# A change to a kernel

A Trainium2 kernel in Tile for eight cores. Each change is traced through the code before it is run; then its result is given, and at the end why.

## The inputs

From the reference program:

~~~python
D_MODEL = 1024
BATCH = 1
SEQ = 2048
DEPTH = 1
GLA_HEADS = 4
GLA_WIDTH = 512
GLA_DV = GLA_WIDTH // GLA_HEADS
GLA_DK = GLA_DV // 2
GLA_KEY = GLA_HEADS * GLA_DK
GATE_RANK = 16
GATE_NORMALIZER = 16.0
GLA_CHUNK = 64
SG_GROUPS = 4
SG_WIDTH = 512
SG_CH = SG_WIDTH // SG_GROUPS
SG_CHUNK = 128
MIX_WIDTH = GLA_WIDTH + SG_WIDTH
D_FF = -(-8 * D_MODEL // (3 * 256)) * 256
NORM_EPS = 1e-5
W_Q = GLA_KEY
W_K = GLA_KEY
W_V = GLA_WIDTH
W_GLR = GATE_RANK
W_GOUT = GLA_WIDTH
W_SU = SG_WIDTH
W_SV = SG_WIDTH
IN_COLS = W_Q + W_K + W_V + W_GLR + W_GOUT + W_SU + W_SV
SPLITS = (W_Q,
          W_Q + W_K,
          W_Q + W_K + W_V,
          W_Q + W_K + W_V + W_GLR,
          W_Q + W_K + W_V + W_GLR + W_GOUT,
          W_Q + W_K + W_V + W_GLR + W_GOUT + W_SU)
kernel_name = "gla_sgu_parallel_hybrid_block"
_first_inputs = setup_float32
_narrow_inputs = setup_float32
~~~

The reference program's inputs, by name, type and shape, before any split over the cores:

~~~text
x: bfloat16 [1, 2048, 1024]
norm1_w: bfloat16 [1, 1024]
w_in: bfloat16 [1, 1024, 2576]
w_gate_up: bfloat16 [1, 16, 256]
b_gate_up: bfloat16 [1, 256]
gla_norm_w: bfloat16 [1, 128]
sg_ln_w: bfloat16 [1, 4, 128]
sg_ln_b: bfloat16 [1, 4, 128]
sg_w_s: bfloat16 [1, 4, 128, 128]
sg_b_s: bfloat16 [1, 4, 128]
w_out: bfloat16 [1, 1024, 1024]
norm2_w: bfloat16 [1, 1024]
w_ffn_gate: bfloat16 [1, 1024, 2816]
w_ffn_up: bfloat16 [1, 1024, 2816]
w_ffn_down: bfloat16 [1, 2816, 1024]
final_norm_w: bfloat16 [1024]
~~~

## The kernel

This version passes the check below.

~~~python
import numpy as np
import ml_dtypes
import concourse.bass as bass
import concourse.tile as tile
from concourse import libnrt, mybir
BF = mybir.dt.bfloat16
F32 = mybir.dt.float32
ACT = mybir.ActivationFunctionType
ALU = mybir.AluOpType
ENG = mybir.EngineType
GROUPS = [list(range(8))]
P = 128
KD = 8
T = 256
NT = 2
FF = 2816
NF = FF // P
EPS = 1e-5
def input_shard_spec():
    return {"x": (None, ("core_a", "core_b", "hbm"), None)}
def _bf(a):
    return np.ascontiguousarray(a.astype(ml_dtypes.bfloat16))
def kernel(tc, ins, outs):
    nc = tc.nc
    out = outs[0]
    x = ins["x"]
    w_in = ins["w_in"]
    w_out = ins["w_out"]
    w_g = ins["w_ffn_gate"]
    w_u = ins["w_ffn_up"]
    w_d = ins["w_ffn_down"]
    V, S, G, PE = nc.vector, nc.scalar, nc.gpsimd, nc.tensor
    ident_d = nc.inline_tensor(_bf(np.eye(P)), name="ident")
    jj, ii = np.meshgrid(np.arange(P), np.arange(P), indexing="ij")
    smask_d = nc.inline_tensor(_bf(jj <= ii), name="smask")
    rr, qq = np.meshgrid(np.arange(8), np.arange(8), indexing="ij")
    rank_d = nc.inline_tensor((qq < rr).astype(np.float32), name="rankmask")
    from contextlib import ExitStack
    with ExitStack() as es:
        cp = es.enter_context(tc.sbuf_pool(name="cst", bufs=1))
        wp = es.enter_context(tc.sbuf_pool(name="wts", bufs=1))
        ap = es.enter_context(tc.sbuf_pool(name="act", bufs=1))
        sp = es.enter_context(tc.sbuf_pool(name="scr", bufs=2))
        gl_cm = tc.sbuf_pool(name="gla", bufs=1)
        gl = gl_cm.__enter__()
        ps = es.enter_context(tc.psum_pool(name="ps", bufs=1))
        def psum(name, tag="mm", bufs=4, dtype=F32, cols=512):
            return ps.tile([P, cols], dtype, name=name, tag=tag, bufs=bufs)
        def route(arm):
            r = arm.logical % 8
            dst = libnrt.logical_to_physical_core_id(arm.logical - r, arm.node_id_4)
            pa = libnrt.PhysicalAddress.from_phys(dst)
            return r, pa, libnrt.get_dma_mask_from_physical(arm.pa.phys, dst)
        def arrivals(arm):
            base = arm.logical - arm.logical % 8
            dst = arm.pa.phys
            return sum(
                bin(libnrt.get_dma_mask_from_physical(libnrt.logical_to_physical_core_id(base + r, arm.node_id_4), dst)).count("1")
                for r in range(1, 8))
        es.enter_context(tc.manual_schedule(engines={ENG.PE, ENG.SP, ENG.DVE, ENG.Activation, ENG.Pool}))
        warm = cp.tile([P, 512], BF, name="warm")
        V.memset(warm[:], 0.0)
        S.preload_act_table_set("natural_log_exp_and_others")
        def small(eng, dst, src):
            eng.dma_start(out=dst, in_=src)
        x_sb = gl.tile([P, NT, 1024], BF, name="x_sb")
        veca = cp.tile([10, P], BF, name="veca")
        ident = cp.tile([P, P], BF, name="ident")
        wgu = cp.tile([16, 256], BF, name="wgu")
        nc.sync.dma_start(out=x_sb[:, 0, :], in_=x[0, 0:P, :])
        nc.sync.dma_start(out=x_sb[:, 1, :], in_=x[0, P:2 * P, :])
        small(nc.sync, veca[0:8, :], ins["norm1_w"][:, :].rearrange("o (k p) -> (o k) p", p=P))
        small(nc.scalar, ident[:], ident_d[:, :])
        small(nc.scalar, veca[8:10, :], ins["b_gate_up"][:, :].rearrange("o (k p) -> (o k) p", p=P))
        small(nc.scalar, wgu[:], ins["w_gate_up"][0, :, :])
        def win_load(t_, lo, n):
            return nc.sync.dma_start(out=t_, in_=w_in[0, :, lo:lo + n].rearrange("(k p) c -> p k c", p=P))
        def wtile(name, n, tag, bufs):
            return wp.tile([P, KD, n], BF, name=name, tag=tag, bufs=bufs)
        wglr = wtile("wglr", 16, "wglr", 1)
        win_load(wglr[:], 1024, 16)
        wqk = wtile("wqk", 512, "wA", 5)
        win_load(wqk[:, :, 256:512], 256, 256)
        wv = wtile("wv", 512, "wA", 5)
        win_load(wv[:], 512, 512)
        win_load(wqk[:, :, 0:256], 0, 256)
        wsv = wtile("wsv", 512, "wA", 5)
        win_load(wsv[:], 2064, 512)
        vecb = cp.tile([17, P], BF, name="vecb")
        smask = cp.tile([P, P], BF, name="smask")
        ws = cp.tile([P, 4, P], BF, name="ws")
        bs_row = cp.tile([1, 512], BF, name="bs_row")
        lnb_bc = cp.tile([P, 512], BF, name="lnb_bc")
        lnw_bc = cp.tile([P, 512], BF, name="lnw_bc")
        rmask = cp.tile([P, 8], F32, name="rmask")
        pid = nc.sync.partition_id()
        small(nc.sync, smask[:], smask_d[:, :])
        small(nc.sync, rmask[:], rank_d[bass.ds(pid, 1), :].broadcast_to([P, 8]))
        mhalf = cp.tile([P, 8], F32, name="mhalf")
        V.memset(mhalf[:], -0.5)
        ones_r = cp.tile([1, P], BF, name="ones_r")
        V.memset(ones_r[:], 1.0)
        ones_c = cp.tile([P, 1], BF, name="ones_c")
        V.memset(ones_c[:], 1.0)
        ones_f = cp.tile([P, P], F32, name="ones_f")
        V.memset(ones_f[:], 1.0)
        qz = gl.tile([P, 2, 2, T], BF, name="qz")
        V.memset(qz[:], 0.0)
        qgz = gl.tile([P, 2, 2, T], BF, name="qgz")
        V.memset(qgz[:], 0.0)
        def mean_eps(tmp, ss, n, scale):
            V.tensor_scalar(tmp[0:ss.shape[0], 0:n], ss, scale, EPS, ALU.mult, ALU.add)
        def rsq(dst, tmp, n):
            G.tensor_tensor(dst, tmp[0:dst.shape[0], 0:n], mhalf[0:dst.shape[0], 0:n], ALU.pow)
        def rstd_of(dst, ss, n, scale):
            tmp = sp.tile([P, 8], F32, name="ms", tag="ms")
            mean_eps(tmp, ss, n, scale)
            rsq(dst, tmp, n)
        def diags(cols):
            out_ = []
            for t in range(NT):
                dg = sp.tile([P, P], F32, name="dg", tag="dg")
                V.tensor_scalar(dg[:], ident[:], cols[:, t:t + 1], None, ALU.mult)
                out_.append(dg)
            return out_
        def row_mm(r_ps, dgs):
            for t in range(NT):
                PE.matmul(r_ps[:, t * P:(t + 1) * P], ones_f[:], dgs[t][:], start=True, stop=True, skip_group_check=True)
        def feat(dst_ps, w, src, c0, j):
            for k in range(KD):
                PE.matmul(dst_ps[:, j * T:(j + 1) * T], w[:, k, c0:c0 + P], src[:, k, :], start=(k == 0), stop=(k == KD - 1))
        def tok(dst_ps, w, src, t):
            for k in range(KD):
                PE.matmul(dst_ps[:], src[:, k, t * P:(t + 1) * P], w[:, k, :], start=(k == 0), stop=(k == KD - 1))
        wm_ps = psum("wm_ps")
        for i in range(5):
            PE.matmul(wm_ps[:], warm[:, 0:P], warm[:], start=True, stop=True)
        vT = cp.tile([P, 32], F32, name="vT")
        nT = ap.tile([P, KD, T], BF, name="nT", tag="nT", bufs=1)
        xT = gl.tile([P, KD, T], BF, name="xT")
        ss1 = cp.tile([P, NT], F32, name="ss1")
        rs1 = cp.tile([P, NT], F32, name="rs1")
        pts = []
        for t in range(NT):
            pt = ps.tile([P, KD, P], BF, name="xT_ps", tag="tr", bufs=2)
            for k in range(KD):
                PE.transpose(pt[:, k, :], x_sb[:, t, k * P:(k + 1) * P], ident[:])
            pts.append(pt)
            junk = sp.tile([P, 1024], BF, name="junk", tag="junk", bufs=1)
            S.activation(junk[:], x_sb[:, t, :], ACT.Square, accum_out=ss1[:, t:t + 1])
            if t == 0:
                va_ps = ps.tile([P, 1024], BF, name="va_ps", tag="mm", bufs=4)
                PE.transpose(va_ps[:, 0:10], veca[0:10, :], ident[0:10, 0:10])
                V.tensor_copy(vT[:, 0:10], va_ps[:, 0:10])
            else:
                rstd_of(rs1[:], ss1[:], 2, 1.0 / 1024)
            for hf in range(2):
                ksl = slice(hf * 4, hf * 4 + 4)
                V.tensor_tensor(nT[:, ksl, t * P:(t + 1) * P], pt[:, ksl, :],
                                vT[:, hf * 4:hf * 4 + 4].unsqueeze(2).broadcast_to([P, 4, P]), ALU.mult)
            if t == 1:
                for i in range(10):
                    PE.matmul(wm_ps[:, 0:P], warm[:, 0:P], warm[:, 0:P], start=True, stop=True)
        for t in range(NT):
            S.copy(xT[:, :, t * P:(t + 1) * P], pts[t][:])
        glr_ps = psum("glr_ps")
        for k in range(KD):
            PE.matmul(glr_ps[0:16, 0:T], wglr[:, k, :], nT[:, k, :], start=(k == 0), stop=(k == KD - 1))
        dg1 = diags(rs1)
        r1_ps = psum("r1_ps")
        row_mm(r1_ps, dg1)
        glr = gl.tile([16, T], BF, name="glr")
        R1 = gl.tile([P, T], F32, name="R1")
        V.tensor_copy(R1[0:16, :], r1_ps[0:16, 0:T])
        V.tensor_tensor(glr[:], glr_ps[0:16, 0:T], R1[0:16, :], ALU.mult)
        V.tensor_copy(R1[:], r1_ps[:, 0:T])
        k_ps = psum("k_ps")
        feat(k_ps, wqk, nT, 256, 0)
        gk = [psum("gk_ps", tag="o", bufs=2) for m in range(2)]
        for m in range(2):
            PE.matmul(gk[m][:, 0:T], wgu[:, m * P:(m + 1) * P], glr[:], start=True, stop=True)
        feat(k_ps, wqk, nT, 256 + P, 1)
        nTs = gl.tile([P, KD, T], BF, name="nTs")
        G.tensor_tensor(nTs[:], nT[:], R1[:].unsqueeze(1).broadcast_to([P, KD, T]), ALU.mult)
        R1b = R1[:].unsqueeze(1).broadcast_to([P, 2, T])
        za = gl.tile([P, 2, T], F32, name="za")
        zm = gl.tile([P, 2, T], F32, name="zm", tag="zm", bufs=1)
        B = gl.tile([P, 2, T], F32, name="B")
        bt = gl.tile([P, 3, 2], F32, name="bt")
        nbt = gl.tile([P, 2], F32, name="nbt")
        DD = gl.tile([P, 3, 2], F32, name="DD")
        ekt = gl.tile([P, 2, T], BF, name="ekt")
        ktot = gl.tile([P, 2, T], BF, name="ktot")
        k_sb = gl.tile([P, 2, T], BF, name="k_sb")
        v_sb = gl.tile([P, NT, 512], BF, name="v_sb")
        for m in range(2):
            S.activation(za[:, m, :], gk[m][:, 0:T], ACT.Abs, bias=vT[:, 8 + m:9 + m])
            S.activation(za[:, m, :], za[:, m, :], ACT.Exp, scale=-1.0)
            S.activation(za[:, m, :], za[:, m, :], ACT.Ln, bias=1.0)
            V.tensor_scalar(zm[:, m, :], gk[m][:, 0:T], vT[:, 8 + m:9 + m], 0.0, ALU.add, ALU.min)
        V.tensor_tensor(k_sb[:], k_ps[:].rearrange("p (m t) -> p m t", m=2), R1b, ALU.mult)
        for m in range(2):
            V.tensor_tensor_scan(B[:, m, :], zm[:, m, :], za[:, m, :], 0.0, ALU.add, ALU.subtract)
            V.tensor_scalar(bt[:, 0:3:2, m], B[:, m, P - 1:T:P], 1.0 / 16, None, ALU.mult)
            for t in range(NT):
                S.activation(ekt[:, m, t * P:(t + 1) * P], B[:, m, t * P:(t + 1) * P], ACT.Exp, scale=-1.0 / 16, bias=bt[:, 2 * t, m:m + 1])
        vps = []
        for t in range(NT):
            v_ps = psum("v_ps")
            tok(v_ps, wv, nT, t)
            vps.append(v_ps)
        V.tensor_scalar(v_sb[:, 0, :], vps[0][:], rs1[:, 0:1], None, ALU.mult)
        V.tensor_tensor(ktot[:, 0, :], k_sb[:, 0, :], ekt[:, 0, :], ALU.mult)
        V.tensor_tensor(bt[:, 1, :], bt[:, 2, :], bt[:, 0, :], ALU.subtract)
        S.activation(DD[:], bt[:], ACT.Exp)
        V.tensor_tensor(ktot[:, 1, :], k_sb[:, 1, :], ekt[:, 1, :], ALU.mult)
        V.tensor_scalar(nbt[:], bt[:, 0, :], -1.0, None, ALU.mult)
        V.tensor_scalar(v_sb[:, 1, :], vps[1][:], rs1[:, 1:2], None, ALU.mult)
        kT = gl.tile([P, NT, 256], BF, name="kT")
        kt_ps = ps.tile([P, NT, 256], BF, name="kt_ps", tag="tr", bufs=2)
        for m in range(2):
            for t in range(NT):
                PE.transpose(kt_ps[:, t, m * P:(m + 1) * P], ktot[:, m, t * P:(t + 1) * P], ident[:])
        V.tensor_copy(kT[:], kt_ps[:])
        ut = [psum("ut_ps") for t in range(NT)]
        for t in range(NT):
            for m in range(2):
                for h in range(2):
                    hd = m * 2 + h
                    PE.matmul(ut[t][h * 64:(h + 1) * 64, m * P:(m + 1) * P], kT[:, t, hd * 64:(hd + 1) * 64], v_sb[:, t, hd * P:(hd + 1) * P],
                              start=True, stop=True, skip_group_check=True)
        u0 = gl.tile([P, 256], F32, name="u0")
        V.tensor_copy(u0[:], ut[0][:, 0:256])
        usend = gl.tile([P, 256], BF, name="usend")
        for m in range(2):
            ucopy = V.scalar_tensor_tensor(usend[:, m * P:(m + 1) * P], u0[:, m * P:(m + 1) * P], DD[:, 1, m:m + 1], ut[1][:, m * P:(m + 1) * P], ALU.mult, ALU.add)
        dsend = gl.tile([P, 2], F32, name="dsend")
        V.tensor_copy(dsend[:], DD[:, 2, :])
        urecv = gl.tile([P, 8, 256], BF, name="urecv")
        drecv = gl.tile([P, 8, 2], F32, name="drecv")
        with tc.collective(replica_groups=GROUPS, shared_outs=[urecv[:], drecv[:]], sems=2) as cc:
            inc = cc.remote_dma_broadcast_einops(urecv[:], usend[:], remote_sem=cc.sems[1], repeat="R p f -> S p R f")
            inc2 = cc.remote_dma_broadcast_einops(drecv[:], dsend[:], remote_sem=cc.sems[0], repeat="R p f -> S p R f")
            cc.wait_inc(cc.sems[0], inc2, acquire=[drecv[:]])
            cc.wait_inc(cc.sems[1], inc, acquire=[urecv[:]])
        wsu = wtile("wsu", 512, "wA", 5)
        held = win_load(wsu[:], 1552, 512)
        tc.add_manual_dep(held.ins, ucopy.ins.name, mybir.DependencyInfo(mybir.DependencyClass.Sync, mybir.DependencyReason.DATA))
        small(nc.sync, lnw_bc[:], ins["sg_ln_w"][:, :, :].rearrange("o g c -> o (g c)").broadcast_to([P, 512]))
        small(nc.sync, lnb_bc[:], ins["sg_ln_b"][:, :, :].rearrange("o g c -> o (g c)").broadcast_to([P, 512]))
        small(nc.sync, vecb[0:8, :], ins["norm2_w"][:, :].rearrange("o (k p) -> (o k) p", p=P))
        small(nc.sync, vecb[8:9, :], ins["gla_norm_w"][:, :])
        small(nc.sync, vecb[9:17, :], ins["final_norm_w"][:].rearrange("(k p) -> k p", p=P))
        small(nc.sync, ws[:], ins["sg_w_s"][0, :, :, :].rearrange("g t s -> t g s"))
        small(nc.sync, bs_row[:], ins["sg_b_s"][:, :, :].rearrange("o g t -> o (g t)"))
        wgo = wtile("wgo", 512, "wA", 5)
        win_load(wgo[:], 1040, 512)
        wo = wp.tile([P, KD, 1024], BF, name="wo", tag="wo", bufs=1)
        for hf in (1, 0):
            nc.sync.dma_start(out=wo[:, hf * 4:hf * 4 + 4, :], in_=w_out[0, hf * 512:(hf + 1) * 512, :].rearrange("(k p) c -> p k c", p=P))
        fgroups = [(i * 512, 512) for i in range(5)] + [(2560, 256)]
        wgt, wut = [], []
        for gi, (lo, n) in enumerate(fgroups):
            for w, lst, nm in ((w_g, wgt, "wg"), (w_u, wut, "wu")):
                a = wtile(f"{nm}{gi}", 512, "wB", 6)[:, :, 0:n]
                nc.sync.dma_start(out=a, in_=w[0, :, lo:lo + n].rearrange("(k p) c -> p k c", p=P))
                lst.append(a)
        wdt = []
        for gi, (lo, n) in enumerate(fgroups):
            d = wp.tile([P, 4, 1024], BF, name=f"wd{gi}", tag="wA", bufs=5) if gi < 5 else wp.tile([P, KD, 1024], BF, name="wd5", tag="wo", bufs=1)
            nc.sync.dma_start(out=d[:, 0:n // P, :], in_=w_d[0, lo:lo + n, :].rearrange("(k p) c -> p k c", p=P))
            wdt.append(d)
        q_ps = psum("q_ps")
        for m in range(2):
            feat(q_ps, wqk, nT, m * P, m)
        Bl = gl.tile([P, 2, 4, 64], F32, name="Bl", tag="zm", bufs=1)
        B4 = B[:].rearrange("p m (c j) -> p m c j", j=64)
        V.tensor_copy(Bl[:, :, 0, :], B4[:, :, 0, :])
        for m in range(2):
            V.tensor_tensor(Bl[:, m, 1:4, :], B4[:, m, 1:4, :], B4[:, m, 0:3, 63:64].broadcast_to([P, 3, 64]), ALU.subtract)
        Bl2 = Bl[:].rearrange("p m c j -> p m (c j)")
        en = gl.tile([P, 2, T], BF, name="en")
        S.activation(en[:], Bl2, ACT.Exp, scale=-1.0 / 16)
        ep = gl.tile([P, 2, T], BF, name="ep")
        S.activation(ep[:], Bl2, ACT.Exp, scale=1.0 / 16)
        eg = gl.tile([P, 2, T], BF, name="eg")
        S.activation(eg[:, :, 0:P], B[:, :, 0:P], ACT.Exp, scale=1.0 / 16)
        for m in range(2):
            S.activation(eg[:, m, P:T], B[:, m, P:T], ACT.Exp, scale=1.0 / 16, bias=nbt[:, m:m + 1])
        q_sb = gl.tile([P, 2, T], BF, name="q_sb")
        V.scalar_tensor_tensor(q_sb[:], q_ps[:].rearrange("p (m t) -> p m t", m=2), 0.125, R1b, ALU.mult, ALU.mult)
        kinv = gl.tile([P, 2, T], BF, name="kinv")
        V.tensor_tensor(kinv[:], k_sb[:], en[:], ALU.mult)
        kend = gl.tile([P, 4, 64], BF, name="kend")
        kv4 = kinv[:].rearrange("p m (t c j) -> p (m t) c j", c=2, j=64)
        ep4 = ep[:].rearrange("p m (t c j) -> p (m t) c j", c=2, j=64)
        V.tensor_tensor(kend[:], kv4[:, :, 0, :], ep4[:, :, 0, 63:64].broadcast_to([P, 4, 64]), ALU.mult)
        for h in range(2):
            hs = slice(h * 64, h * 64 + 64)
            V.tensor_tensor(qz[hs, h, :, :], q_sb[hs, :, :], ep[hs, :, :], ALU.mult)
        for h in range(2):
            hs = slice(h * 64, h * 64 + 64)
            G.tensor_tensor(qgz[hs, h, :, :], q_sb[hs, :, :], eg[hs, :, :], ALU.mult)
        Dm = gl.tile([P, 8, 2], F32, name="Dm")
        om = gl.tile([P, 8], F32, name="om")
        V.tensor_scalar(om[:], rmask[:], -1.0, 1.0, ALU.mult, ALU.add)
        Q = gl.tile([P, 8, 2], F32, name="Q")
        V.memset(Q[:, 6, :], 1.0)
        V.tensor_tensor(Dm[:], drecv[:], rmask[:].unsqueeze(2).broadcast_to([P, 8, 2]), ALU.mult)
        V.tensor_tensor(Dm[:], Dm[:], om[:].unsqueeze(2).broadcast_to([P, 8, 2]), ALU.add)
        for r in range(5, -1, -1):
            V.tensor_tensor(Q[:, r, :], Q[:, r + 1, :], Dm[:, r + 1, :], ALU.mult)
        W = gl.tile([P, 8, 2], F32, name="W")
        V.tensor_tensor(W[:, 0:7, :], Q[:, 0:7, :], rmask[:, 0:7].unsqueeze(2).broadcast_to([P, 7, 2]), ALU.mult)
        uw = gl.tile([P, 7, 256], BF, name="uw")
        for m, E in ((1, G), (0, V)):
            E.tensor_tensor(uw[:, :, m * P:(m + 1) * P], urecv[:, 0:7, m * P:(m + 1) * P], W[:, 0:7, m:m + 1].broadcast_to([P, 7, P]), ALU.mult)
        vh = gl.tile([P, NT, 512], BF, name="vh")
        vn = gl.tile([P, NT, 512], BF, name="vn")
        sT = gl.tile([P, NT, 4, P], BF, name="sT")
        svs = []
        for t in range(NT):
            sv_ps = psum("sv_ps")
            tok(sv_ps, wsv, nTs, t)
            sv = sp.tile([P, 512], BF, name="sv", tag="sv")
            S.activation(sv[:], sv_ps[:], ACT.Gelu)
            svs.append(sv)
        for t in range(NT):
            s_ps = psum("s_ps")
            for m in range(2):
                for h in range(2):
                    hd = m * 2 + h
                    PE.matmul(s_ps[:, hd * P:(hd + 1) * P], kinv[:, m, t * P:(t + 1) * P], qz[:, h, m, t * P:(t + 1) * P],
                              start=True, stop=True, skip_group_check=True)
            for m in range(2):
                for h in range(2):
                    hd = m * 2 + h
                    PE.matmul(s_ps[0:64, hd * P + 64:(hd + 1) * P], kend[:, m * 2 + t, :], qz[:, h, m, t * P + 64:(t + 1) * P],
                              start=True, stop=True, skip_group_check=True)
            V.tensor_tensor(sT[:, t, :, :], s_ps[:].rearrange("p (h i) -> p h i", h=4),
                            smask[:].unsqueeze(1).broadcast_to([P, 4, P]), ALU.mult)
        nbs, rss = [], []
        for t in range(NT):
            st6 = sp.tile([P, 4, 6], F32, name="st6", tag="st6")
            mv = sp.tile([P, 4, 2], F32, name="mv", tag="mv")
            for g in range(4):
                V.bn_stats(st6[:, g, :], svs[t][:, g * P:(g + 1) * P])
            for g in range(4):
                V.bn_aggr(mv[:, g, :], st6[:, g, :])
            rs = sp.tile([P, 4], F32, name="rs_ln", tag="rs_ln")
            rstd_of(rs[:], mv[:, :, 1], 4, 1.0)
            nb = sp.tile([P, 4], F32, name="nb", tag="nb")
            V.scalar_tensor_tensor(nb[:], mv[:, :, 0], -1.0, rs[:], ALU.mult, ALU.mult)
            rss.append(rs)
            nbs.append(nb)
        si_ps = psum("si_ps")
        for r in range(7):
            PE.matmul(si_ps[:, 0:256], ident[:], uw[:, r, :], start=(r == 0), stop=(r == 6))
        sinb = gl.tile([P, NT, 256], BF, name="sinb")
        V.tensor_copy(sinb[:, 0, :], si_ps[:, 0:256])
        for m in range(2):
            ms_ = slice(m * P, (m + 1) * P)
            V.scalar_tensor_tensor(sinb[:, 1, ms_], si_ps[:, ms_], DD[:, 0, m:m + 1], u0[:, ms_], ALU.mult, ALU.add)
        su = gl.tile([P, 4, T], BF, name="su")
        for j in range(2):
            su_ps = psum("su_ps")
            for i in range(2):
                feat(su_ps, wsu, nTs, (j * 2 + i) * P, i)
            S.activation(su[:, j * 2:j * 2 + 2, :], su_ps[:].rearrange("p (i t) -> p i t", i=2), ACT.Gelu)
            t = j
            for g in range(4):
                S.activation(vn[:, t, g * P:(g + 1) * P], svs[t][:, g * P:(g + 1) * P], ACT.Identity, scale=rss[t][:, g:g + 1], bias=nbs[t][:, g:g + 1])
            G.tensor_tensor(vn[:, t, :], vn[:, t, :], lnw_bc[:], ALU.mult)
            G.tensor_tensor(vh[:, t, :], vn[:, t, :], lnb_bc[:], ALU.add)
        vb_ps = ps.tile([P, 1024], BF, name="vb_ps", tag="tr", bufs=2)
        PE.transpose(vb_ps[:, 0:17], vecb[0:17, :], ident[0:17, 0:17])
        V.tensor_copy(vT[:, 10:27], vb_ps[:, 0:17])
        wt_ps = ps.tile([P, 4, P], BF, name="wt_ps", tag="tr", bufs=2)
        for g in range(4):
            PE.transpose(wt_ps[:, g, :], ws[:, g, :], ident[:])
        wsT = cp.tile([P, 4, P], BF, name="wsT")
        V.tensor_tensor(wsT[:], wt_ps[:], smask[:].unsqueeze(1).broadcast_to([P, 4, P]), ALU.mult)
        sgo = gl.tile([P, NT, 512], BF, name="sgo")
        ops_ = [psum("o_ps", tag="o", bufs=2) for t in range(NT)]
        for t in range(NT):
            go_ps = psum("go_ps")
            tok(go_ps, wgo, nTs, t)
            S.activation(sgo[:, t, :], go_ps[:], ACT.Silu)
            o_ps = ops_[t]
            for hd in range(4):
                m, h = hd // 2, hd % 2
                osl = o_ps[:, hd * P:(hd + 1) * P]
                PE.matmul(osl, sT[:, t, hd, :], v_sb[:, t, hd * P:(hd + 1) * P], start=(hd == 0), stop=False, skip_group_check=True)
                PE.matmul(osl, qgz[:, h, m, t * P:(t + 1) * P], sinb[:, t, m * P:(m + 1) * P], start=False, stop=(hd == 3), skip_group_check=True)
        ogs, ros = [], []
        for t in range(NT):
            so = sp.tile([P, 4], F32, name="so", tag="so")
            jk = sp.tile([P, P], BF, name="jk", tag="jk")
            for hd in range(4):
                S.activation(jk[:], ops_[t][:, hd * P:(hd + 1) * P], ACT.Square, accum_out=so[:, hd:hd + 1])
            ro = sp.tile([P, 4], F32, name="ro", tag="ro")
            rstd_of(ro[:], so[:], 4, 1.0 / P)
            og = sp.tile([P, 512], BF, name="og", tag="og")
            V.tensor_tensor(og[:], ops_[t][:], sgo[:, t, :], ALU.mult)
            ogs.append(og)
            ros.append(ro)
        mixT = gl.tile([P, KD, T], BF, name="mixT")
        for t in range(NT):
            mx_ps = psum("mx_ps")
            for g in range(4):
                gsl = slice(g * P, (g + 1) * P)
                PE.matmul(mx_ps[:, gsl], vh[:, t, gsl], wsT[:, g, :], start=True, stop=False, skip_group_check=True)
                PE.matmul(mx_ps[:, gsl], ones_r[:], bs_row[:, gsl], start=False, stop=True, skip_group_check=True)
            V.tensor_tensor(mixT[:, 4:8, t * P:(t + 1) * P], mx_ps[:].rearrange("p (g t) -> p g t", g=4), su[:, :, t * P:(t + 1) * P], ALU.mult)
        def normed_o():
            for t in range(NT):
                do = sp.tile([P, 4, P], BF, name="do", tag="do")
                V.tensor_tensor(do[:], ident[:].unsqueeze(1).broadcast_to([P, 4, P]), ros[t][:].unsqueeze(2).broadcast_to([P, 4, P]), ALU.mult)
                ot_ps = ps.tile([P, 4, P], F32, name="ot_ps", tag="tr", bufs=2)
                for hd in range(4):
                    PE.matmul(ot_ps[:, hd, :], ogs[t][:, hd * P:(hd + 1) * P], do[:, hd, :], start=True, stop=True, skip_group_check=True)
                V.tensor_scalar(mixT[:, 0:4, t * P:(t + 1) * P], ot_ps[:], vT[:, 18:19], None, ALU.mult)
        hps = []
        for ks in (range(4, 8), range(4)):
            if ks[0] == 0:
                normed_o()
            for j in range(4):
                if ks[0] == 4:
                    hps.append(psum("h_ps"))
                for i in range(2):
                    d0 = (j * 2 + i) * P
                    for k in ks:
                        PE.matmul(hps[j][:, i * T:(i + 1) * T], wo[:, k, d0:d0 + P], mixT[:, k, :], start=(k == 4 and i == 0), stop=(k == 3), skip_group_check=True)
        hT = ap.tile([P, KD, T], F32, name="hT")
        n2T = ap.tile([P, KD, T], BF, name="n2T", tag="nT", bufs=1)
        sq2 = gl.tile([P, KD, T], BF, name="sq2")
        for j in range(4):
            jsl = slice(j * 2, j * 2 + 2)
            V.tensor_tensor(hT[:, jsl, :], hps[j][:].rearrange("p (i t) -> p i t", i=2), xT[:, jsl, :], ALU.add)
            for i in range(2):
                k = j * 2 + i
                V.tensor_scalar(n2T[:, k, :], hT[:, k, :], vT[:, 10 + k:11 + k], None, ALU.mult)
            S.activation(sq2[:, jsl, :], hT[:, jsl, :], ACT.Square)
        S.preload_act_table_set("silu_and_others")
        def gate_up(dst, w, fp, ks):
            for i in range(2):
                f = fp * 2 + i
                for k in ks:
                    PE.matmul(dst[:, i * T:(i + 1) * T], w[f // 4][:, k, (f % 4) * P:(f % 4) * P + P], n2T[:, k, :],
                              start=(k == 0 and i == 0), stop=(k == KD - 1), skip_group_check=True)
        ab = [(psum("a_ps"), psum("b_ps"))]
        for ks in (range(6), range(6, 8)):
            gate_up(ab[0][0], wgt, 0, ks)
            gate_up(ab[0][1], wut, 0, ks)
        ss2_ps = psum("ss2_ps", tag="tr", bufs=2)
        for t in range(NT):
            for k in range(KD):
                PE.matmul(ss2_ps[:, t:t + 1], sq2[:, k, t * P:(t + 1) * P], ones_c[:], start=(k == 0), stop=(k == KD - 1), skip_group_check=True)
        rs2 = cp.tile([P, NT], F32, name="rs2")
        rstd_of(rs2[:], ss2_ps[:, 0:NT], 2, 1.0 / 1024)
        dg2 = diags(rs2)
        gl_cm.__exit__(None, None, None)
        fp_ = es.enter_context(tc.sbuf_pool(name="ffn", bufs=1, reuse_waits="tile"))
        gT = fp_.tile([P, NF, T], BF, name="gT")
        dfw = fp_.tile([P, KD, P], BF, name="dfw")
        R2 = fp_.tile([P, T], F32, name="R2")
        R2b = R2[:].unsqueeze(1).broadcast_to([P, 2, T])
        ev = [fp_.tile([P, 8, 1024], BF, name=f"every{i}") for i in range(2)]
        for k in range(KD):
            G.tensor_scalar(dfw[:, k, :], ident[:], vT[:, 19 + k:20 + k], None, ALU.mult)
        for e in ev:
            G.memset(e[:], 0.0)
        yhs = [fp_.tile([P, KD, P], BF, name=f"yh{i}") for i in range(2)]
        sqfs = [fp_.tile([P, KD, P], BF, name=f"sqf{i}") for i in range(2)]
        for i in range(2):
            G.memset(yhs[i][:], 0.0)
            G.memset(sqfs[i][:], 0.0)
        r2_ps = psum("r2_ps", tag="tr", bufs=2)
        for fp in range(NF // 2):
            if fp:
                ab.append((psum("a_ps"), psum("b_ps")))
                gate_up(ab[fp][0], wgt, fp, range(KD))
                if fp == 1:
                    row_mm(r2_ps, dg2)
                    V.tensor_copy(R2[:], r2_ps[:, 0:T])
                gate_up(ab[fp][1], wut, fp, range(KD))
            a_ps, b_ps = ab[fp]
            if fp == 0:
                continue
            for q in ((0, 1) if fp == 1 else (fp,)):
                a_ps, b_ps = ab[q]
                ar = fp_.tile([P, 2, T], F32, name="ar", tag="ar", bufs=2)
                V.tensor_tensor(ar[:], a_ps[:].rearrange("p (i t) -> p i t", i=2), R2b, ALU.mult)
                sl = fp_.tile([P, 2, T], BF, name="sl", tag="sl", bufs=2)
                S.activation(sl[:], ar[:], ACT.Silu)
                br = fp_.tile([P, 2, T], F32, name="br", tag="br", bufs=2)
                V.tensor_tensor(br[:], b_ps[:].rearrange("p (i t) -> p i t", i=2), R2b, ALU.mult)
                V.tensor_tensor(gT[:, q * 2:q * 2 + 2, :], br[:], sl[:], ALU.mult)
        pieces = [(0, 128, 0, 0), (128, 80, 1, 0), (208, 48, 1, 80)]
        with tc.collective(replica_groups=GROUPS, shared_outs=[e[:] for e in ev], sems=3) as cc:
            class Piece:
                def __init__(self, pi):
                    self.pi = pi
                    self.lo, self.n, self.e, self.p0 = pieces[pi]
                    self.y = [psum("y_ps", tag="o", bufs=2) for _ in range(2)]
                    self.yh = yhs[pi % 2]
                    self.sq = sqfs[pi % 2]
                    self.last = pi == len(pieces) - 1
                    self.ss = None
                def ysl(self, d):
                    return self.y[d % 2][:, (d // 2) * P:(d // 2) * P + self.n]
                def mm(self, d, fs):
                    for f in fs:
                        PE.matmul(self.ysl(d), wdt[f // 4][:, f % 4, d * P:(d + 1) * P], gT[:, f, self.lo:self.lo + self.n],
                                  start=(f == 0 and d < 2), stop=(f == NF - 1), skip_group_check=True)
                def evac(self, d):
                    n = self.n
                    V.tensor_tensor(self.yh[:, d, 0:n], self.ysl(d), hT[:, d, self.lo:self.lo + n], ALU.add)
                    if not self.last or d == KD - 1:
                        V.tensor_tensor(self.sq[:, d, 0:n], self.yh[:, d, 0:n], self.yh[:, d, 0:n], ALU.mult)
                    else:
                        S.activation(self.sq[:, d, 0:n], self.yh[:, d, 0:n], ACT.Square)
                def fold(self, d):
                    if self.ss is None:
                        self.ss = psum("ss_ps", tag="tr", bufs=2)
                        self.fins = [psum("fin_ps") for _ in range(2)]
                    PE.matmul(self.ss[:, 0:1], self.sq[:, d, :], ones_c[:], start=(d == 0), stop=(d == KD - 1), skip_group_check=True)
                    PE.matmul(self.fins[d // 4][:, (d % 4) * P:(d % 4 + 1) * P], self.yh[:, d, :], dfw[:, d, :], start=True, stop=True, skip_group_check=True)
                def finish(self):
                    n, pi, lo, p0 = self.n, self.pi, self.lo, self.p0
                    e = ev[self.e]
                    rsf = fp_.tile([P, 1], F32, name="rsf", tag="rsf", bufs=2)
                    rstd_of(rsf[0:n, :], self.ss[0:n, 0:1], 1, 1.0 / 1024)
                    fin = fp_.tile([P, 1024], BF, name="fin", tag="fin", bufs=2)
                    S.activation(fin[0:n, 0:512], self.fins[0][0:n, :], ACT.Copy, scale=rsf[0:n, :])
                    if self.last:
                        V.tensor_scalar(fin[0:n, 512:1024], self.fins[1][0:n, :], rsf[0:n, :], None, ALU.mult)
                    else:
                        S.activation(fin[0:n, 512:1024], self.fins[1][0:n, :], ACT.Copy, scale=rsf[0:n, :])
                    for arm in tc.SwitchCoreId([ENG.Pool], n=128):
                        r, pa, mask = route(arm)
                        if r == 0:
                            cc.wait_entry_barrier(synchronizes=[e_[:] for e_ in ev])
                            cc.wait_inc(cc.sems[pi], arrivals(arm), acquire=[e[:]])
                        else:
                            cc.remote_dma(e[p0:p0 + n, r, :], fin[0:n, :], remote_sem=cc.sems[pi],
                                          pid=pa.pnc, routing_id=pa.rid, dma_engine_mask=mask)
                    orow = out[0].rearrange("(r t) c -> t r c", r=8)[lo:lo + n]
                    nc.sync.dma_start(out=orow[:, 0, :], in_=fin[0:n, :])
                    nc.sync.dma_start(out=orow[:, 1:8, :], in_=e[p0:p0 + n, 1:8, :])
            prev = None
            for pi in range(len(pieces)):
                pc = Piece(pi)
                if pi == 0:
                    for d in range(2):
                        pc.mm(d, range(NF - 2))
                for d in range(KD):
                    pc.mm(d, range(NF - 2, NF) if pi == 0 and d < 2 else range(NF))
                    pc.evac(d)
                    if prev is not None and d < 2:
                        prev.fold(KD - 2 + d)
                        if d == 1:
                            prev.finish()
                    if d >= 2:
                        pc.fold(d - 2)
                prev = pc
            prev.fold(KD - 2)
            prev.fold(KD - 1)
            prev.finish()
~~~

## The check

Each version is built for the chip and then run in the instruction-level simulator with its race detector on. The run must end, and the outputs must be finite and agree with the reference within bounds. A version can fail by a data race, a semaphore race, a deadlock, NaN or inf, wrong values, a read of memory that it has not written, or a refusal by the build. The simulator fills memory that was never written with NaN and refuses most reads of bytes that still belong to an earlier tile. Tile gives a tile its slot at its first write; tiles of one tag take their slots in the order in which the code first writes them, while other ready work may be reordered; a deadlock over slots is found when the kernel is built.

## Change 1, to the kernel above

~~~diff
--- before.py
+++ after.py
@@ -96,6 +96,8 @@
         pid = nc.sync.partition_id()
         small(nc.sync, smask[:], smask_d[:, :])
         small(nc.sync, rmask[:], rank_d[bass.ds(pid, 1), :].broadcast_to([P, 8]))
+        epsc = cp.tile([P, 1], F32, name="epsc")
+        V.memset(epsc[:], EPS)
         mhalf = cp.tile([P, 8], F32, name="mhalf")
         V.memset(mhalf[:], -0.5)
         ones_r = cp.tile([1, P], BF, name="ones_r")
@@ -142,9 +144,9 @@
         rs1 = cp.tile([P, NT], F32, name="rs1")
         pts = []
         for t in range(NT):
-            pt = ps.tile([P, KD, P], BF, name="xT_ps", tag="tr", bufs=2)
+            pt = [ps.tile([P, 4, P], BF, name="xT_ps", tag=("tr", "o")[t], bufs=2) for _ in range(2)]
             for k in range(KD):
-                PE.transpose(pt[:, k, :], x_sb[:, t, k * P:(k + 1) * P], ident[:])
+                PE.transpose(pt[k // 4][:, k % 4, :], x_sb[:, t, k * P:(k + 1) * P], ident[:])
             pts.append(pt)
             junk = sp.tile([P, 1024], BF, name="junk", tag="junk", bufs=1)
             S.activation(junk[:], x_sb[:, t, :], ACT.Square, accum_out=ss1[:, t:t + 1])
@@ -156,13 +158,18 @@
                 rstd_of(rs1[:], ss1[:], 2, 1.0 / 1024)
             for hf in range(2):
                 ksl = slice(hf * 4, hf * 4 + 4)
-                V.tensor_tensor(nT[:, ksl, t * P:(t + 1) * P], pt[:, ksl, :],
+                if t == 1 and hf == 1:
+                    for k in range(4, 8):
+                        S.activation(nT[:, k, P:T], pt[1][:, k - 4, :], ACT.Copy, scale=vT[:, k:k + 1])
+                    continue
+                V.tensor_tensor(nT[:, ksl, t * P:(t + 1) * P], pt[hf][:],
                                 vT[:, hf * 4:hf * 4 + 4].unsqueeze(2).broadcast_to([P, 4, P]), ALU.mult)
             if t == 1:
                 for i in range(10):
                     PE.matmul(wm_ps[:, 0:P], warm[:, 0:P], warm[:, 0:P], start=True, stop=True)
         for t in range(NT):
-            S.copy(xT[:, :, t * P:(t + 1) * P], pts[t][:])
+            for hf in range(2):
+                S.copy(xT[:, hf * 4:hf * 4 + 4, t * P:(t + 1) * P], pts[t][hf][:])
         glr_ps = psum("glr_ps")
         for k in range(KD):
             PE.matmul(glr_ps[0:16, 0:T], wglr[:, k, :], nT[:, k, :], start=(k == 0), stop=(k == KD - 1))
@@ -214,14 +221,14 @@
         V.tensor_tensor(bt[:, 1, :], bt[:, 2, :], bt[:, 0, :], ALU.subtract)
         S.activation(DD[:], bt[:], ACT.Exp)
         V.tensor_tensor(ktot[:, 1, :], k_sb[:, 1, :], ekt[:, 1, :], ALU.mult)
-        V.tensor_scalar(nbt[:], bt[:, 0, :], -1.0, None, ALU.mult)
-        V.tensor_scalar(v_sb[:, 1, :], vps[1][:], rs1[:, 1:2], None, ALU.mult)
+        S.activation(v_sb[:, 1, :], vps[1][:], ACT.Copy, scale=rs1[:, 1:2])
         kT = gl.tile([P, NT, 256], BF, name="kT")
         kt_ps = ps.tile([P, NT, 256], BF, name="kt_ps", tag="tr", bufs=2)
         for m in range(2):
             for t in range(NT):
                 PE.transpose(kt_ps[:, t, m * P:(m + 1) * P], ktot[:, m, t * P:(t + 1) * P], ident[:])
         V.tensor_copy(kT[:], kt_ps[:])
+        V.tensor_scalar(nbt[:], bt[:, 0, :], -1.0, None, ALU.mult)
         ut = [psum("ut_ps") for t in range(NT)]
         for t in range(NT):
             for m in range(2):
@@ -230,7 +237,7 @@
                     PE.matmul(ut[t][h * 64:(h + 1) * 64, m * P:(m + 1) * P], kT[:, t, hd * 64:(hd + 1) * 64], v_sb[:, t, hd * P:(hd + 1) * P],
                               start=True, stop=True, skip_group_check=True)
         u0 = gl.tile([P, 256], F32, name="u0")
-        V.tensor_copy(u0[:], ut[0][:, 0:256])
+        S.copy(u0[:], ut[0][:, 0:256])
         usend = gl.tile([P, 256], BF, name="usend")
         for m in range(2):
             ucopy = V.scalar_tensor_tensor(usend[:, m * P:(m + 1) * P], u0[:, m * P:(m + 1) * P], DD[:, 1, m:m + 1], ut[1][:, m * P:(m + 1) * P], ALU.mult, ALU.add)
@@ -339,7 +346,7 @@
                               start=True, stop=True, skip_group_check=True)
             V.tensor_tensor(sT[:, t, :, :], s_ps[:].rearrange("p (h i) -> p h i", h=4),
                             smask[:].unsqueeze(1).broadcast_to([P, 4, P]), ALU.mult)
-        nbs, rss = [], []
+        mvs, nbs, rss = [], [], []
         for t in range(NT):
             st6 = sp.tile([P, 4, 6], F32, name="st6", tag="st6")
             mv = sp.tile([P, 4, 2], F32, name="mv", tag="mv")
@@ -349,10 +356,12 @@
                 V.bn_aggr(mv[:, g, :], st6[:, g, :])
             rs = sp.tile([P, 4], F32, name="rs_ln", tag="rs_ln")
             rstd_of(rs[:], mv[:, :, 1], 4, 1.0)
-            nb = sp.tile([P, 4], F32, name="nb", tag="nb")
-            V.scalar_tensor_tensor(nb[:], mv[:, :, 0], -1.0, rs[:], ALU.mult, ALU.mult)
             rss.append(rs)
-            nbs.append(nb)
+            mvs.append(mv)
+        su = gl.tile([P, 4, T], BF, name="su")
+        su_pss = [psum("su_ps")]
+        for i in range(2):
+            feat(su_pss[0], wsu, nTs, i * P, i)
         si_ps = psum("si_ps")
         for r in range(7):
             PE.matmul(si_ps[:, 0:256], ident[:], uw[:, r, :], start=(r == 0), stop=(r == 6))
@@ -361,12 +370,15 @@
         for m in range(2):
             ms_ = slice(m * P, (m + 1) * P)
             V.scalar_tensor_tensor(sinb[:, 1, ms_], si_ps[:, ms_], DD[:, 0, m:m + 1], u0[:, ms_], ALU.mult, ALU.add)
-        su = gl.tile([P, 4, T], BF, name="su")
+        su_pss.append(psum("su_ps"))
+        for i in range(2):
+            feat(su_pss[1], wsu, nTs, (2 + i) * P, i)
+        for t in range(NT):
+            nb = sp.tile([P, 4], F32, name="nb", tag="nb")
+            V.scalar_tensor_tensor(nb[:], mvs[t][:, :, 0], -1.0, rss[t][:], ALU.mult, ALU.mult)
+            nbs.append(nb)
         for j in range(2):
-            su_ps = psum("su_ps")
-            for i in range(2):
-                feat(su_ps, wsu, nTs, (j * 2 + i) * P, i)
-            S.activation(su[:, j * 2:j * 2 + 2, :], su_ps[:].rearrange("p (i t) -> p i t", i=2), ACT.Gelu)
+            S.activation(su[:, j * 2:j * 2 + 2, :], su_pss[j][:].rearrange("p (i t) -> p i t", i=2), ACT.Gelu)
             t = j
             for g in range(4):
                 S.activation(vn[:, t, g * P:(g + 1) * P], svs[t][:, g * P:(g + 1) * P], ACT.Identity, scale=rss[t][:, g:g + 1], bias=nbs[t][:, g:g + 1])
@@ -381,52 +393,62 @@
         wsT = cp.tile([P, 4, P], BF, name="wsT")
         V.tensor_tensor(wsT[:], wt_ps[:], smask[:].unsqueeze(1).broadcast_to([P, 4, P]), ALU.mult)
         sgo = gl.tile([P, NT, 512], BF, name="sgo")
+        mixT = gl.tile([P, KD, T], BF, name="mixT")
         ops_ = [psum("o_ps", tag="o", bufs=2) for t in range(NT)]
-        for t in range(NT):
-            go_ps = psum("go_ps")
-            tok(go_ps, wgo, nTs, t)
-            S.activation(sgo[:, t, :], go_ps[:], ACT.Silu)
+        def o_mm(t):
             o_ps = ops_[t]
             for hd in range(4):
                 m, h = hd // 2, hd % 2
                 osl = o_ps[:, hd * P:(hd + 1) * P]
                 PE.matmul(osl, sT[:, t, hd, :], v_sb[:, t, hd * P:(hd + 1) * P], start=(hd == 0), stop=False, skip_group_check=True)
                 PE.matmul(osl, qgz[:, h, m, t * P:(t + 1) * P], sinb[:, t, m * P:(m + 1) * P], start=False, stop=(hd == 3), skip_group_check=True)
-        ogs, ros = [], []
-        for t in range(NT):
-            so = sp.tile([P, 4], F32, name="so", tag="so")
-            jk = sp.tile([P, P], BF, name="jk", tag="jk")
-            for hd in range(4):
-                S.activation(jk[:], ops_[t][:, hd * P:(hd + 1) * P], ACT.Square, accum_out=so[:, hd:hd + 1])
-            ro = sp.tile([P, 4], F32, name="ro", tag="ro")
-            rstd_of(ro[:], so[:], 4, 1.0 / P)
-            og = sp.tile([P, 512], BF, name="og", tag="og")
-            V.tensor_tensor(og[:], ops_[t][:], sgo[:, t, :], ALU.mult)
-            ogs.append(og)
-            ros.append(ro)
-        mixT = gl.tile([P, KD, T], BF, name="mixT")
-        for t in range(NT):
+        def mix_mm(t):
             mx_ps = psum("mx_ps")
             for g in range(4):
                 gsl = slice(g * P, (g + 1) * P)
                 PE.matmul(mx_ps[:, gsl], vh[:, t, gsl], wsT[:, g, :], start=True, stop=False, skip_group_check=True)
                 PE.matmul(mx_ps[:, gsl], ones_r[:], bs_row[:, gsl], start=False, stop=True, skip_group_check=True)
             V.tensor_tensor(mixT[:, 4:8, t * P:(t + 1) * P], mx_ps[:].rearrange("p (g t) -> p g t", g=4), su[:, :, t * P:(t + 1) * P], ALU.mult)
-        def normed_o():
-            for t in range(NT):
-                do = sp.tile([P, 4, P], BF, name="do", tag="do")
-                V.tensor_tensor(do[:], ident[:].unsqueeze(1).broadcast_to([P, 4, P]), ros[t][:].unsqueeze(2).broadcast_to([P, 4, P]), ALU.mult)
-                ot_ps = ps.tile([P, 4, P], F32, name="ot_ps", tag="tr", bufs=2)
-                for hd in range(4):
-                    PE.matmul(ot_ps[:, hd, :], ogs[t][:, hd * P:(hd + 1) * P], do[:, hd, :], start=True, stop=True, skip_group_check=True)
-                V.tensor_scalar(mixT[:, 0:4, t * P:(t + 1) * P], ot_ps[:], vT[:, 18:19], None, ALU.mult)
+        ogs, ros, sos = [], [], []
+        go_ps = [None, None]
+        for t in range(NT):
+            go_ps[t] = psum("go_ps")
+            tok(go_ps[t], wgo, nTs, t)
+            S.activation(sgo[:, t, :], go_ps[t][:], ACT.Silu)
+            if t == 0:
+                o_mm(0)
+                o_mm(1)
+                for u in range(NT):
+                    so = sp.tile([P, 4], F32, name="so", tag="so")
+                    jk = sp.tile([P, P], BF, name="jk", tag="jk")
+                    for hd in range(4):
+                        S.activation(jk[:], ops_[u][:, hd * P:(hd + 1) * P], ACT.Square, accum_out=so[:, hd:hd + 1])
+                    sos.append(so)
+            mix_mm(t)
+        for t in range(NT):
+            ro = sp.tile([P, 4], F32, name="ro", tag="ro")
+            rstd_of(ro[:], sos[t][:], 4, 1.0 / P)
+            og = sp.tile([P, 512], BF, name="og", tag="og")
+            V.tensor_tensor(og[:], ops_[t][:], sgo[:, t, :], ALU.mult)
+            ogs.append(og)
+            ros.append(ro)
+        dos = []
+        for t in range(NT):
+            do = sp.tile([P, 4, P], BF, name="do", tag="do")
+            V.tensor_tensor(do[:], ident[:].unsqueeze(1).broadcast_to([P, 4, P]), ros[t][:].unsqueeze(2).broadcast_to([P, 4, P]), ALU.mult)
+            dos.append(do)
+        def normed_o(t):
+            ot_ps = ps.tile([P, 4, P], F32, name="ot_ps", tag="tr", bufs=2)
+            for hd in range(4):
+                PE.matmul(ot_ps[:, hd, :], ogs[t][:, hd * P:(hd + 1) * P], dos[t][:, hd, :], start=True, stop=True, skip_group_check=True)
+            V.tensor_scalar(mixT[:, 0:4, t * P:(t + 1) * P], ot_ps[:], vT[:, 18:19], None, ALU.mult)
         hps = []
         for ks in (range(4, 8), range(4)):
-            if ks[0] == 0:
-                normed_o()
             for j in range(4):
                 if ks[0] == 4:
                     hps.append(psum("h_ps"))
+                    if j >= 2:
+                        normed_o(j - 2)
                 for i in range(2):
                     d0 = (j * 2 + i) * P
                     for k in ks:
@@ -437,9 +459,9 @@
         for j in range(4):
             jsl = slice(j * 2, j * 2 + 2)
             V.tensor_tensor(hT[:, jsl, :], hps[j][:].rearrange("p (i t) -> p i t", i=2), xT[:, jsl, :], ALU.add)
-            for i in range(2):
-                k = j * 2 + i
-                V.tensor_scalar(n2T[:, k, :], hT[:, k, :], vT[:, 10 + k:11 + k], None, ALU.mult)
+            k = j * 2
+            V.tensor_scalar(n2T[:, k, :], hT[:, k, :], vT[:, 10 + k:11 + k], None, ALU.mult)
+            S.activation(n2T[:, k + 1, :], hT[:, k + 1, :], ACT.Copy, scale=vT[:, 11 + k:12 + k])
             S.activation(sq2[:, jsl, :], hT[:, jsl, :], ACT.Square)
         S.preload_act_table_set("silu_and_others")
         def gate_up(dst, w, fp, ks):
@@ -465,11 +487,11 @@
         dfw = fp_.tile([P, KD, P], BF, name="dfw")
         R2 = fp_.tile([P, T], F32, name="R2")
         R2b = R2[:].unsqueeze(1).broadcast_to([P, 2, T])
-        ev = [fp_.tile([P, 8, 1024], BF, name=f"every{i}") for i in range(2)]
+        ev = [fp_.tile([P, 8, 1024], BF, name=f"every{i}") for i in range(3)]
         for k in range(KD):
             G.tensor_scalar(dfw[:, k, :], ident[:], vT[:, 19 + k:20 + k], None, ALU.mult)
         for e in ev:
-            G.memset(e[:], 0.0)
+            G.memset(e[0:96, :, :], 0.0)
         yhs = [fp_.tile([P, KD, P], BF, name=f"yh{i}") for i in range(2)]
         sqfs = [fp_.tile([P, KD, P], BF, name=f"sqf{i}") for i in range(2)]
         for i in range(2):
@@ -496,7 +518,8 @@
                 br = fp_.tile([P, 2, T], F32, name="br", tag="br", bufs=2)
                 V.tensor_tensor(br[:], b_ps[:].rearrange("p (i t) -> p i t", i=2), R2b, ALU.mult)
                 V.tensor_tensor(gT[:, q * 2:q * 2 + 2, :], br[:], sl[:], ALU.mult)
-        pieces = [(0, 128, 0, 0), (128, 80, 1, 0), (208, 48, 1, 80)]
+        S.preload_act_table_set("sqrt_and_others")
+        pieces = [(0, 96, 0, 0), (96, 96, 1, 0), (192, 64, 2, 0)]
         with tc.collective(replica_groups=GROUPS, shared_outs=[e[:] for e in ev], sems=3) as cc:
             class Piece:
                 def __init__(self, pi):
@@ -530,7 +553,8 @@
                     n, pi, lo, p0 = self.n, self.pi, self.lo, self.p0
                     e = ev[self.e]
                     rsf = fp_.tile([P, 1], F32, name="rsf", tag="rsf", bufs=2)
-                    rstd_of(rsf[0:n, :], self.ss[0:n, 0:1], 1, 1.0 / 1024)
+                    S.activation(rsf[0:n, :], self.ss[0:n, 0:1], ACT.Sqrt, scale=1.0 / 1024, bias=epsc[0:n, :])
+                    V.reciprocal(rsf[0:n, :], rsf[0:n, :])
                     fin = fp_.tile([P, 1024], BF, name="fin", tag="fin", bufs=2)
                     S.activation(fin[0:n, 0:512], self.fins[0][0:n, :], ACT.Copy, scale=rsf[0:n, :])
                     if self.last:
@@ -540,8 +564,8 @@
                     for arm in tc.SwitchCoreId([ENG.Pool], n=128):
                         r, pa, mask = route(arm)
                         if r == 0:
-                            cc.wait_entry_barrier(synchronizes=[e_[:] for e_ in ev])
-                            cc.wait_inc(cc.sems[pi], arrivals(arm), acquire=[e[:]])
+                            cc.wait_entry_barrier(synchronizes=[e[p0:p0 + n, :, :]])
+                            cc.wait_inc(cc.sems[pi], arrivals(arm), acquire=[e[p0:p0 + n, :, :]])
                         else:
                             cc.remote_dma(e[p0:p0 + n, r, :], fin[0:n, :], remote_sem=cc.sems[pi],
                                           pid=pa.pnc, routing_id=pa.rid, dma_engine_mask=mask)
~~~

### Trace

1. The hunks in order:
 - `epsc` [P,1] F32 is added to `cp`.
 - The x transposes are split into half-bank tiles, on tag `tr` for t=0 and `o` for t=1. A quarter of `nT` moves to Activation, and the `xT` copies are split.
 - `v_sb[:, 1]` and `u0` move to Activation; `nbt` moves later.
 - `nb` moves later through `mvs`. The two `su_ps` tiles are issued around `si_ps`.
 - The go/o/mix section is reordered and `normed_o` is split per t.
 - Half of `n2T` moves to Activation.
 - `ev` goes from 2 to 3 tiles, with memsets on partitions 0:96.
 - A sqrt table preload is added and `pieces` becomes 96/96/64.
 - `rsf` comes from Sqrt and reciprocal.
 - The barrier and acquire are narrowed to a slice.

2. Do the new transposes get banks? `pt[k // 4][:, k % 4, :]` is 4·128·2 = 1024 B, padded to one bank. For t=0 the two `tr` slots are taken, for t=1 the two `o` slots. k=0 gives tile 0 row 0, k=5 tile 1 row 1, k=7 tile 1 row 3. The next users are `gk` (`o`, two) and `kt_ps` (`tr`). They need the `S.copy(xT...)` reads done; those four copies come before the first `za` activation on Activation, and none waits on `gk`. No cycle.

3. Is `nT` fully written? t=0: DVE writes both halves. t=1: hf=0 on DVE from `pt[0]`; hf=1 on Activation, k=4..7, from `pt[1][:, k - 4, :]`, followed by `continue`. The scale `vT[:, k:k + 1]` is F32, written at t=0 by `V.tensor_copy(vT[:, 0:10], ...)`. All 8 k are covered, and the warm matmuls still run after the hf loop.

4. `v_sb[:, 1]` uses `rs1[:, 1:2]`, produced long before. `u0` is read by `usend` and `sinb` under the same name. `nbt` is still written before `eg` reads it as bias. All three close on Tile's tracked dependencies.

5. Could the `mm` ring stick? First writes run sv0, sv1, s0, s1, su0, si, su1, go0, mx0, go1, mx1, h0..h3 over four slots. su0 takes sv0's slot (freed by Gelu), si sv1's, su1 s0's (freed by the `sT` multiply), go0 s1's. mx0 wants su0's slot, freed by the first su Gelu. That Gelu precedes the `sgo` Silu on Activation and does not need mx0. go1 takes si's slot, freed by the `sinb` operations; mx1 takes su1's. Each freeing read stands earlier on its queue than anything that waits for the new tile. The `vn` activations need `nbs`, which DVE makes after `sinb`; `sinb` needs only `si_ps`, already issued. It closes.

6. Does the mix/normed reorder read too early? `o_mm(0)` and `o_mm(1)` precede the Square loop. Two `so` tiles sit on two buffers. On DVE, mix evacuations 0 and 1 come before `ro`, `og` and `dos`. PE reaches `normed_o(0)` at j=2 and `normed_o(1)` at j=3, after h0 and h1. These use `dos` and `tr` slots freed by `vT[:, 10:27]` and `wsT`. The second pass, ks=0..3, reads `mixT[:, 0:4]` after both. No unwritten read.

7. `n2T`: per j, DVE writes k=2j and Activation k=2j+1, so j=0 gives 0,1 and j=3 gives 6,7. Scale `vT[:, 11 + k:12 + k]` is column 10+(k+1). Correct.

8. Are the pieces consistent? Token ranges are 0..96, 96..192 and 192..256, each with its own tile at p0=0. Memset covers 0:96, and the reads `e[p0:p0 + n, 1:8, :]` reach at most 96. Piece 2 reuses `yhs[0]`, whose columns 64..96 keep piece 0 values; only rows 0:64 of `fins` and `ss` are used. The slice barrier and acquire cover exactly the bytes then read, and three semaphores still serve three pieces.

9. `rsf` = sqrt(ss/1024 + EPS), then reciprocal in place. `epsc` is set over all 128 partitions. The Trainium skill recommends VectorE's reciprocal with a Sqrt ACTIVATE in place of the Rsqrt function; here the order is Sqrt then reciprocal, the same value. The preload stands after the last Silu.

10. Does the third `every` tile fit? Each is 8·1024·2 = 16384 B per partition, reserved whatever the memset range. Totals while `fp_` is open:
 - `wp`: wA 5·8192 = 40960, wB 6·8192 = 49152, wo 16384, wglr 256; sum 106752.
 - `ap`: 4096 + 8192 = 12288.
 - `cp`: about 8800 (four 1024 rows, warm and wsT 1024 each, the rest small).
 - `sp`: dg 1024, junk 2048, sv 2048, og 2048, do 2048, jk 512, st6 192, small ones about 384; about 10304.
 - `fp_`: gT 11264, dfw 2048, R2 1024, yh 4096, sqf 4096, ar 4096, sl 2048, br 4096, fin 4096, rsf 64, and ev 3·16384 = 49152; sum 86080.

11. The sum is about 224224 B. Before the change it was about 207840 B. The `gl` pool is closed before `fp_` opens and is near 65000 B, so it does not set the peak. The Trainium skill gives 224 KiB active per partition and about 208 KiB = 212992 B usable after the 16 KiB descriptor scratch. The old total fits with about 5150 B spare; the new one is over by about 11 KiB. Against the full 229376 B it would fit with about 5150 B spare, so the finding depends on the scratch being reserved. No printed line changes that reservation.

12. Weighing: no ordering, value or slot fault was found; the riskiest reordered access is mx0 on su0's slot, closed by the su Gelu preceding the Silu. The one fault is space, met at build on every schedule if the 16 KiB reservation holds. The forecast is a build refusal for want of SBUF, with real doubt over the reservation.

Verdict before the run: the build refuses it (chance of passing: 40 in 100).

### Result

The version was refused by the build.

~~~text
ValueError: Not enough space for pool "ffn" with 84.0625 kb per partition, max_allocated=0 in MemoryType.SB. There was 72.9375 kb per partition left
Pool allocated at kernel.py:551
~~~

## Trying a fix

Steps 10 and 11 found it: the third `ev` tile brings `ffn` to 84.0625 KiB against 72.9375 left, 11.125 over. `wd5` fills 4096 of its 16384 B slot `wo`; a slot of its own size frees `wo` for that third tile.

~~~diff
--- before.py
+++ after.py
@@ -275,5 +275,5 @@
         wdt = []
         for gi, (lo, n) in enumerate(fgroups):
-            d = wp.tile([P, 4, 1024], BF, name=f"wd{gi}", tag="wA", bufs=5) if gi < 5 else wp.tile([P, KD, 1024], BF, name="wd5", tag="wo", bufs=1)
+            d = wp.tile([P, 4, 1024], BF, name=f"wd{gi}", tag="wA", bufs=5) if gi < 5 else wp.tile([P, 2, 1024], BF, name="wd5", tag="wd5", bufs=1)
             nc.sync.dma_start(out=d[:, 0:n // P, :], in_=w_d[0, lo:lo + n, :].rearrange("(k p) c -> p k c", p=P))
             wdt.append(d)
@@ -488,5 +488,6 @@
         R2 = fp_.tile([P, T], F32, name="R2")
         R2b = R2[:].unsqueeze(1).broadcast_to([P, 2, T])
-        ev = [fp_.tile([P, 8, 1024], BF, name=f"every{i}") for i in range(3)]
+        ev = [fp_.tile([P, 8, 1024], BF, name=f"every{i}") for i in range(2)]
+        ev.append(wp.tile([P, KD, 1024], BF, name="every2", tag="wo", bufs=1))
         for k in range(KD):
             G.tensor_scalar(dfw[:, k, :], ident[:], vT[:, 19 + k:20 + k], None, ALU.mult)
~~~

`ffn` falls to 68.0625 KiB and the extra 4 KiB in `wp` leaves 68.9375. `gl`, about 63.4 KiB, also still fits. The memset of `every2` waits for the `wo` matmuls, which stand earlier on PE and need nothing later from Pool. The doubts are a shared output in a reused slot and the narrowed barrier slices, which the refusal kept from running. Chance of passing: 73 in 100.

The patched version passed the check.

The run confirms that the pools now fit and that the shared output in slot `wo` and the slice barriers pass together; the patched version was not run on a chip. The patch cures the fault and keeps three pieces. It gives up 4096 B in `wp` for `wd5`, leaving 0.875 KiB spare, and makes the `every2` memset wait for the readers of `wo`. No other place needs mending.

## Why change 1 failed

The message's own rule decides: a pool must fit the space that the pools still open leave per partition. The Trainium skill's page on SBUF agrees, with about 208 KiB usable. `G.memset(e[0:96, :, :], 0.0)` saves nothing, since the free dimension sets a tile's bytes. Before the change `range(2)` protected these lines: `ffn` then needed 69696 B. The space left was 74720 B, since `epsc`, padded to 32 B, was not yet in `cp`, so 5024 B were to spare.

On a chip. The build refuses this version, so no program exists and nothing reaches a chip.

The trace in hindsight. The forecast was right. Steps 10 and 11 decided it, and both hold: the total for `fp_` and the shortage of about 11 KiB agree with the message.

One word of step 8 is too strong. The slice `e[p0:p0 + n, :, :]` also covers index 0 of the second dimension, while the store reads only `e[p0:p0 + n, 1:8, :]`, so the barrier and the acquire cover more than "exactly" the bytes read.

Step 10's other pools sum to 138144 B, while 212992 − 74688 gives 138304 B. So the limit is 160 B below 212992 B, which is only about right; nothing is missing from its totals. Its total before the change also counts the 32 B of `epsc`, so the spare before the change was 5024 B rather than about 5150 B. With `epsc` and two tiles it would be 4992 B.

Step 5 says that `sinb` needs only `si_ps`. Its second half also reads `DD[:, 0, m:m + 1]` and `u0`; both are written earlier and need nothing from these tiles, so the finding stands.

The doubt of step 11 is settled: against the full 229376 B the pool would have fitted, so the 16 KiB is reserved. The refusal kept the ordering and slot findings of steps 2 to 9 from being run; the patched version, which keeps those lines, passed.

To carry over. When a change adds a tile or a buffer to a pool, add up in bytes all the pools open at the same time and compare with about 208 KiB per partition; a memset or use on fewer partitions does not shrink the tile.
